# A change to a kernel

A Trainium2 kernel in Tile for eight cores. Each change is traced through the code before it is run; then its result is given, and at the end why.

## The inputs

From the reference program:

~~~python
D_MODEL = 1024
BATCH = 1
SEQ = 2048
DEPTH = 1
CTX_LEN = 256
GRID_W = 64
ROPE_THETA = 10000.0
Q_BLOCK = 128
LN_EPS = 1e-5
RMS_EPS = 1e-6
SUBLN_EPS = 1e-5
MLA_HEADS = 8
MLA_NOPE = 64
MLA_ROPE = 32
MLA_V = 64
MLA_Q_LORA = 384
MLA_KV_LORA = 256
MLA_WIDTH = MLA_HEADS * MLA_V
MLA_SCALE = (MLA_NOPE + MLA_ROPE) ** -0.5
DIFF_HEADS = 4
DIFF_HD = 64
DIFF_WIDTH = DIFF_HEADS * 2 * DIFF_HD
DIFF_SCALE = DIFF_HD ** -0.5
IN_SPLITS = (
    MLA_Q_LORA,
    MLA_KV_LORA,
    MLA_ROPE,
    MLA_WIDTH,
    DIFF_WIDTH,
    DIFF_WIDTH,
    DIFF_WIDTH,
    DIFF_WIDTH,
    2 * D_MODEL,
)
N_IN = sum(IN_SPLITS)
IN_OFFSETS = tuple(int(o) for o in np.cumsum(IN_SPLITS)[:-1])
ALPHA = (2 * DEPTH) ** 0.25
BETA = (8 * DEPTH) ** -0.25
kernel_name = "hybrid_mla_diffattn_dit_layer"
_drawn_inputs = setup_float32
def setup_float32(seed: int = 0) -> dict:
    key = jax.random.key(0)
    ks = jax.random.split(key, 20)
    nrm = lambda k, shape, s: jax.random.normal(k, shape, jnp.float32) * s
    L, D = DEPTH, D_MODEL
    return {
        "x": nrm(ks[0], (BATCH, SEQ, D), 1.0),
        "c": nrm(ks[1], (BATCH, D), 1.0),
        "ctx": nrm(ks[2], (BATCH, CTX_LEN, D), 1.0),
        "c_ctx": nrm(ks[3], (D,), 1.0),
        "w_mod": nrm(ks[4], (L, D, 3 * D), 0.5 * D ** -0.5),
        "b_mod": nrm(ks[5], (L, 3 * D), 0.01),
        "w_in": nrm(ks[6], (L, D, N_IN), D ** -0.5),
        "mla_q_norm": 1.0 + nrm(ks[7], (L, MLA_Q_LORA), 0.01),
        "mla_kv_norm": 1.0 + nrm(ks[8], (L, MLA_KV_LORA), 0.01),
        "w_uq": nrm(ks[9], (L, MLA_Q_LORA, MLA_HEADS * (MLA_NOPE + MLA_ROPE)), MLA_Q_LORA ** -0.5),
        "w_ukv": nrm(ks[10], (L, MLA_KV_LORA, MLA_HEADS * (MLA_NOPE + MLA_V)), MLA_KV_LORA ** -0.5),
        "diff_lambda": nrm(ks[11], (L, 4, DIFF_HD), 0.1),
        "diff_subln": 1.0 + nrm(ks[12], (L, 2 * DIFF_HD), 0.01),
        "w_oa": nrm(ks[13], (L, MLA_WIDTH, D), BETA * MLA_WIDTH ** -0.5),
        "w_ob": nrm(ks[14], (L, DIFF_WIDTH, D), BETA * DIFF_WIDTH ** -0.5),
        "w_out": nrm(ks[15], (L, D, D), BETA * D ** -0.5),
        "ln_g": 1.0 + nrm(ks[16], (L, D), 0.01),
        "ln_b": nrm(ks[17], (L, D), 0.01),
    }
def setup_float32(seed=0):
    import zlib
    import numpy as np
    out = dict(_drawn_inputs(seed))
    spreads = {}
    factors = {'ctx': 8.0,
     'c_ctx': 8.0,
     'b_mod': 8.0,
     'mla_q_norm': 8.0,
     'mla_kv_norm': 8.0,
     'w_uq': 8.0,
     'w_ukv': 6.794,
     'diff_lambda': 8.0,
     'diff_subln': 64.0,
     'w_oa': 6.748,
     'ln_g': 31.871,
     'ln_b': 32.84,
     'w_ob': 3.148}
    for name, (base, spread) in spreads.items():
        noise = np.random.default_rng([zlib.crc32(name.encode()), seed]).standard_normal(out[name].shape)
        drawn = base * np.exp(spread * noise) if base else spread * noise
        out[name] = __import__('jax').numpy.asarray(drawn.astype(out[name].dtype))
    for name, factor in factors.items():
        out[name] = (out[name] * factor).astype(out[name].dtype)
    return out
def setup_inputs():
    return {k: jnp.asarray(v).astype(jnp.bfloat16) for k, v in setup_float32(0).items()}
~~~

## The kernel

This version passes the check below. Parts that the changes do not touch are left out, as marked.

~~~python
import numpy as np
from contextlib import ExitStack
from concourse import mybir
import concourse.bass as bass
from concourse.kernels.custom_comms.mesh import tile_mesh_allgather_device, tile_mesh_alltoall_device
F32 = mybir.dt.float32
R32 = mybir.dt.float32r
BF = mybir.dt.bfloat16
ACT = mybir.ActivationFunctionType
ALU = mybir.AluOpType
AX = mybir.AxisListType
ALL = ("core_a", "core_b", "hbm")
GROUPS = [list(range(8))]
MLA_SCALE = 96.0 ** -0.5
DIFF_SCALE = 64.0 ** -0.5
ALPHA = 2.0 ** 0.25
def input_shard_spec():
    return {
        "x": (None, ALL, None),
        "w_mod": (None, None, ALL),
        "b_mod": (None, ALL),
    }
def _rope_rows(d_dim, half, tok):
    inv = 10000.0 ** (-np.arange(half, dtype=np.float64) / half)
    pos = [tok // 64, tok % 64]
    ang = np.zeros((d_dim, len(tok)))
    for d in range(d_dim):
        ang[d] = pos[d // (2 * half)] * inv[d % half]
    return np.cos(ang), np.sin(ang)
def _rope_perm(d_dim, half):
    p = np.zeros((d_dim, d_dim))
    for d in range(d_dim):
        if d % (2 * half) < half:
            p[d + half, d] = -1.0
        else:
            p[d - half, d] = 1.0
    return p
def kernel(tc, ins, outs):
# ... lines 39 to 43 left out
    for r in range(8):
# ... lines 45 to 47 left out
        td.append(np.tile(np.stack([cd, sd], 1)[:, :, None, :], (2, 1, 2, 1)))
        tq.append(np.tile(np.stack([cq_, sq_], 1), (4, 1, 1)))
# ... lines 50 to 57 left out
    E = mybir.EngineType
    with ExitStack() as st:
# ... lines 60 to 62 left out
        PE_ = tc.sbuf_pool(name="pe", bufs=1, side="right")
        pe = PE_.__enter__()
        WS = tc.sbuf_pool(name="wsm", bufs=3, side="right")
        wsm = WS.__enter__()
        PA = tc.sbuf_pool(name="pa", bufs=1, side="right")
        pa_ = PA.__enter__()
        psx = st.enter_context(tc.psum_pool(name="psx", bufs=1))
        PG = tc.psum_pool(name="psg0", bufs=7)
# ... lines 71 to 73 left out
        U = lambda f, *a: (lambda: f(*a))
        def gen(shape, dtype=F32, name="g"):
            return gen_pool[0].tile(shape, dtype, name=name, tag="g")
        def aux(shape, dtype=F32, name="x"):
            return psx.tile(shape, dtype, name=name, tag="x")
        def wtile(n, name="wg"):
            return wgp.tile([128, 8, n], BF, name=name, tag="wg")
        def stile(shape, name):
            return wsm.tile(shape, BF, name=name, tag="ws")
        def hold(t, src):
            nc.vector.tensor_copy(t, src)
        cin = per.tile([128, 2, 8], BF, name="cin")
        nc.sync.dma_start(out=cin[:, 0, :], in_=ins["c"][0].rearrange("(p k) -> p k", k=8))
        nc.sync.dma_start(out=cin[:, 1, :], in_=ins["c_ctx"].rearrange("(p k) -> p k", k=8))
        bm = per.tile([1, 384], BF, name="bm")
# ... lines 89 to 91 left out
        xo = per.tile([128, 2, 1024], BF, name="xo")
        nc.sync.dma_start(out=xo[:], in_=ins["x"][0].rearrange("(i p) d -> p i d", p=128))
        cstb = per.tile([128, 3, 128], BF, name="cstb")
        nc.sync.dma_start(out=cstb[:], in_=cst_d[:, :, :])
        idb, prd = cstb[:, 0, :], cstb[:, 1, :]
        co = pa_.tile([128, 2, 1024], BF, name="co")
        nc.sync.dma_start(out=co[:], in_=ins["ctx"][0].rearrange("(i p) d -> p i d", p=128))
        QTd = per.tile([128, 2176], BF, name="QTd")
        KTd = per.tile([128, 2304], BF, name="KTd")
        Vd = per.tile([128, 18, 129], BF, name="Vd")
        QT = per.tile([128, 2048], R32, name="QT")
        KT = per.tile([128, 2304], R32, name="KT")
        Vm = per.tile([128, 18, 65], BF, name="Vm")
        onf = pe.tile([128, 256], F32, name="onf")
        nc.gpsimd.memset(onf[:], 1.0)
        one4 = per.tile([1, 2, 2], BF, name="one4")
        nc.vector.memset(one4[:], 0.0)
        nc.vector.memset(one4[:, :, 0:1], 1.0)
        onesb = per.tile([128, 128], BF, name="onesb")
# ... lines 111 to 117 left out
        ones = pe.tile([128, 2], R32, name="ones")
        nc.vector.tensor_copy(ones[:], onf[:, 0:2])
        th = per.tile([128, 2, 8], F32, name="th")
        nc.scalar.activation(th[:], cin[:], ACT.Tanh, scale=0.5)
        s2 = per.tile([128, 2, 8], F32, name="s2")
        nc.vector.scalar_tensor_tensor(s2[:], th[:], 1.0, cin[:], op0=ALU.add, op1=ALU.mult)
        nc.vector.tensor_scalar(s2[:], s2[:], 0.5, None, op0=ALU.mult)
        sc = per.tile([128, 8, 2, 2], BF, name="sc")
# ... lines 126 to 132 left out
        for j in range(3):
            for k in range(8):
                nc.tensor.matmul(pm[:, j].rearrange("p v h -> p (v h)"), wm[:, k, j * 128:(j + 1) * 128], sc[:, k].rearrange("p v h -> p (v h)"), start=(k == 0), stop=False)
            nc.tensor.matmul(pm[:, j].rearrange("p v h -> p (v h)"), bm[0:1, j * 128:(j + 1) * 128], one4[:].rearrange("p v h -> p (v h)"), start=False, stop=True)
        m6 = per.tile([128, 3, 2], F32, name="m6")
        nc.vector.tensor_reduce(m6[:], pm[:], axis=AX.X, op=ALU.add)
        mod8 = per.tile([128, 8, 6], F32, name="mod8")
# ... lines 140 to 143 left out
        qnb = pe.tile([128, 5], BF, name="qnb")
        wc1 = stile([128, 8, 288], "wc1")
        wc2 = stile([128, 8, 384], "wc2")
        tabd = pe.tile([128, 2, 2, 256], BF, name="tabd")
        tabq = pe.tile([128, 2, 256], F32, name="tabq")
        wdk, wdq, wdv = wtile(512, "wdk"), wtile(512, "wdq"), wtile(512, "wdv")
        wukv = stile([128, 2, 8, 128], "wukv")
        wukvR = pe.tile([128, 2, 1024], R32, name="wukvR")
        wuqR = pe.tile([128, 3, 768], R32, name="wuqR")
        wcr = pe.tile([128, 2, 128], R32, name="wcr")
# ... lines 154 to 167 left out
        idf = per.tile([128, 128], F32, name="idf")
        nc.vector.tensor_copy(idf[:], idb)
        idr = per.tile([128, 128], R32, name="idr")
        nc.vector.tensor_copy(idr[:], idb)
        prq = pe.tile([128, 128], R32, name="prq")
        nc.vector.tensor_copy(prq[:], cstb[:, 2, :])
        xT = pa_.tile([128, 2, 8, 128], BF, name="xT")
        cT = pa_.tile([128, 2, 8, 128], BF, name="cT")
        pts_c = []
        for p in range(2):
            pt = gen([128, 8, 128], BF)
            for k in range(8):
                nc.tensor.transpose(pt[:, k, :], xo[:, p, k * 128:(k + 1) * 128], idb)
            nc.scalar.copy(xT[:, p], pt[:])
        for p in range(2):
            pt = gen([128, 8, 128], BF)
            for k in range(8):
                nc.tensor.transpose(pt[:, k, :], co[:, p, k * 128:(k + 1) * 128], idb)
            pts_c.append(pt)
        mod = per.tile([128, 24, 2], F32, name="mod")
        nc.vector.tensor_copy(mod[:].rearrange("p b v -> p (b v)"), mod8[:].rearrange("p r s -> p (r s)"))
        nc.vector.tensor_scalar(mod[:, 8:16, :], mod[:, 8:16, :], 1.0, None, op0=ALU.add)
        for p in range(2):
            nc.vector.tensor_copy(cT[:, p], pts_c[p][:])
        wcR = pa_.tile([128, 8, 672], R32, name="wcR")
        hr = pa_.tile([128, 8, 512], R32, name="hr")
        hball = per.tile([128, 8, 512], BF, name="hball")
        half = lambda t, k, o: t[:, k, o:o + 256].rearrange("p (a i) -> p a i", a=2)
        for k in range(8):
            nc.gpsimd.tensor_copy(wcR[:, k, 384:672], wc1[:, k, :])
            nc.vector.tensor_scalar(half(hr, k, 0), cT[:, :, k, :], mod[:, 8 + k, 1:2], mod[:, k, 1:2], op0=ALU.mult, op1=ALU.add)
            nc.scalar.activation(half(hr, k, 256), xT[:, :, k, :], ACT.Identity, scale=mod[:, 8 + k, 0:1], bias=mod[:, k, 0:1])
        for k in range(8):
            nc.vector.tensor_copy(wcR[:, k, 0:384], wc2[:, k, :])
        def warm(t, n):
            for i in range(n):
                nc.tensor.matmul(t[:], idb, xo[:, i % 2, 0:512], start=True, stop=True)
        warm(gen([128, 512]), 6)
        craw = pa_.tile([128, 2, 512], F32, name="craw")
        pkv = [gen([128, 512]) for _ in range(3)]
        for k in range(8):
            for t in range(3):
                lo = 384 + t * 128 if t < 2 else 544
                nc.tensor.matmul(pkv[t][:], wcR[:, k, lo:lo + 128], hr[:, k, :], start=(k == 0), stop=(k == 7))
        psr = gen([128, 4, 2])
        csqs = []
        for t in range(2):
            csq = wk.tile([128, 512], R32, name="csq", tag="w1")
            nc.scalar.activation(csq[:], pkv[t][:], ACT.Square)
            csqs.append(csq)
        nc.scalar.copy(KT[64:96, 0:256], pkv[2][96:128, 0:256])
        kraw = pa_.tile([128, 256], R32, name="kraw")
        nc.scalar.copy(kraw[:], pkv[2][:, 256:512])
        for k in range(8):
            nc.gpsimd.tensor_scalar(half(hball, k, 256), xT[:, :, k, :], mod[:, 8 + k, 0:1], mod[:, k, 0:1], op0=ALU.mult, op1=ALU.add)
        for t in range(2):
            nc.vector.tensor_copy(craw[:, t, :], pkv[t][:])
        qn = pe.tile([128, 5], F32, name="qn")
        nc.vector.tensor_copy(qn[:], qnb[:])
        cqR = pe.tile([128, 3, 256], R32, name="cqR")
        for i in range(4):
            for u in range(2):
                nc.tensor.matmul(psr[:, i, :], csqs[u][:, i * 128:(i + 1) * 128], ones[:], start=(u == 0), stop=(u == 1))
        prot = gen([128, 256])
        nc.tensor.matmul(prot[:], prq[:], kraw[:], start=True, stop=True)
        for k in range(8):
            nc.gpsimd.tensor_scalar(half(hball, k, 0), cT[:, :, k, :], mod[:, 8 + k, 1:2], mod[:, k, 1:2], op0=ALU.mult, op1=ALU.add)
        ka = pa_.tile([128, 256], F32, name="ka")
        kb = pa_.tile([128, 256], F32, name="kb")
        krs = pe.tile([128, 256], R32, name="krs")
        def rsqrt_steps(dst, src, n, eps, t):
            I32 = mybir.dt.int32
            v = nc.vector
            steps = []
            x = src
            if n is not None:
                x = t[1]
                steps.append(lambda: v.tensor_scalar(x, src, 1.0 / n, eps, op0=ALU.mult, op1=ALU.add))
            steps.append(lambda: v.tensor_scalar(dst.bitcast(I32), x.bitcast(I32), 1, None, op0=ALU.logical_shift_right))
            steps.append(lambda: v.tensor_scalar(dst.bitcast(I32), dst.bitcast(I32), -1, 0x5F3759DF, op0=ALU.mult, op1=ALU.add))
            for _ in range(3):
                steps.append(lambda: v.scalar_tensor_tensor(t[0], dst, -0.5, x, op0=ALU.mult, op1=ALU.mult))
                steps.append(lambda: v.tensor_tensor(t[0], t[0], dst, op=ALU.mult))
                steps.append(lambda: v.scalar_tensor_tensor(dst, t[0], 1.5, dst, op0=ALU.add, op1=ALU.mult))
            return steps
        def rsqrt(*a):
            for f in rsqrt_steps(*a):
                f()
        sK = pe.tile([64, 8, 256], BF, name="sK")
        sQ = pe.tile([64, 8, 256], BF, name="sQ")
        sV = pe.tile([128, 8, 2, 129], BF, name="sV")
        sMV = pe.tile([128, 8, 2, 65], BF, name="sMV")
        nc.gpsimd.memset(sV[:, :, :, 128:129], 1.0)
        nc.gpsimd.memset(sMV[:, :, :, 64:65], 2.0)
        def qk_mm(w, jj):
            pq_ = gen([128, 2, 256])
            for b in range(2):
                j = 2 * jj + b
                for k in range(8):
                    nc.tensor.matmul(pq_[:, b, :], w[:, k, j * 128:(j + 1) * 128], hball[:, k, 256:512], start=(k == 0), stop=(k == 7))
            qk = wk.tile([128, 2, 256], BF, name="qk", tag="w1")
            nc.scalar.copy(qk[:], pq_[:])
            return qk, jj
        def qk_rope(st_, dst, between=()):
            qk, jj = st_
            between = list(between) + [lambda: None] * 4
            pr = gen([128, 2, 256])
            nc.tensor.matmul(pr[:], prd, qk[:], start=True, stop=True)
            t1 = wk.tile([128, 2, 256], BF, name="t1", tag="w2")
            nc.vector.tensor_tensor(t1[:], qk[:], tabd[:, 0], op=ALU.mult)
            between[0]()
            t2 = wk.tile([128, 2, 256], BF, name="t2", tag="w3")
            nc.vector.tensor_tensor(t2[:], pr[:], tabd[:, 1], op=ALU.mult)
            between[1]()
            for o in range(2):
                nc.vector.tensor_tensor(dst[:, 4 * jj + o:4 * jj + o + 3:2, :], t1[64 * o:64 * o + 64], t2[64 * o:64 * o + 64], op=ALU.add)
                between[2 + o]()
        a0 = qk_mm(wdk, 0)
        rc6 = pe.tile([128, 3, 4], F32, name="rc6")
        nc.vector.tensor_scalar(rc6[:, 1], psr[:, :, 0], 1.0 / 256, 1e-6, op0=ALU.mult, op1=ALU.add)
        steps = rsqrt_steps(rc6[:, 2], rc6[:, 1], None, None, (rc6[:, 0],))
        a1 = qk_mm(wdk, 1)
        qk_rope(a0, sK, steps[0:4])
        b0 = qk_mm(wdq, 0)
        qk_rope(a1, sK, steps[4:8])
        b1 = qk_mm(wdq, 1)
        qk_rope(b0, sQ, steps[8:])
        dgs = []
        for i in range(4):
            dg = pa_.tile([128, 128], F32, name=f"dgr{i}")
            nc.vector.tensor_scalar(dg[:], idf[:], rc6[:, 2, i:i + 1], None, op0=ALU.mult)
            dgs.append(dg)
        def v_mm(t):
            pv = gen([128, 4, 128])
            for k in range(8):
                nc.tensor.matmul(pv[:].rearrange("p a b -> p (a b)"), hball[:, k, 256 + t * 128:384 + t * 128], wdv[:, k, :], start=(k == 0), stop=(k == 7))
            nc.scalar.copy(sV[:, 0::2, t, 0:128], pv[:])
            nc.scalar.copy(sV[:, 1::2, t, 0:128], pv[:])
        v_mm(0)
        qk_rope(b1, sQ)
        v_mm(1)
        for k in range(2):
            nc.gpsimd.tensor_copy(wukvR[:, k, 0:512].rearrange("p (h n) -> p h n", h=8), wukv[:, k, :, 0:64])
            nc.gpsimd.tensor_copy(wukvR[:, k, 512:1024].rearrange("p (h n) -> p h n", h=8), wukv[:, k, :, 64:128])
        for k in range(3):
            nc.gpsimd.tensor_copy(wuqR[:, k, 0:256].rearrange("p (h n) -> p h n", h=8), wuq[:, k, :, 64:96])
            nc.gpsimd.tensor_copy(wuqR[:, k, 256:768].rearrange("p (h n) -> p h n", h=8), wuq[:, k, :, 0:64])
        nc.scalar.copy(wcr[:], wukv[:, :, bass.ds(pid_act, 1), :].rearrange("p k o n -> p k (o n)"))
        pid_pe = nc.tensor.partition_id()
        pkc = gen([64, 256])
        for k in range(8):
            nc.tensor.matmul(pkc[:], wdk[:, k, bass.ds(pid_pe * 64, 64)], hball[:, k, 0:256], start=(k == 0), stop=(k == 7))
        nc.scalar.copy(KTd[0:64, 0:256], pkc[:])
        pv = gen([128, 2, 128])
        for i in range(2):
            for k in range(8):
                nc.tensor.matmul(pv[:, i, :], hball[:, k, i * 128:(i + 1) * 128], wdv[:, k, bass.ds((pid_pe // 2) * 128, 128)], start=(k == 0), stop=(k == 7))
        nc.scalar.copy(Vd[:, 0:2, 0:128], pv[:])
        def exchange(pairs):
            with tc.collective(replica_groups=GROUPS, shared_outs=[o for o, _ in pairs], sems=len(pairs)) as cc:
                for (o, i), sem in zip(pairs, cc.sems):
                    if len(i.shape) == 3:
                        cc.remote_dma_broadcast_einops(o, i, remote_sem=sem, rearrange="R p S f -> S p R f")
                    else:
                        cc.remote_dma_broadcast_einops(o, i, remote_sem=sem, repeat="R p f -> S p R f")
                for (o, _), sem in zip(pairs, cc.sems):
                    cc.wait_inc(sem, 16, acquire=[o])
        exchange([(KTd[0:64, 256:2304].rearrange("d (r i) -> d r i", r=8), sK[:]),
                  (QTd[0:64, 0:2048].rearrange("d (r i) -> d r i", r=8), sQ[:]),
                  (Vd[:, 2:18, :].rearrange("p (r t) d -> p r (t d)", r=8), sV[:].rearrange("p h t d -> p h (t d)"))])
        nc.vector.tensor_tensor(ka[96:128], kraw[96:128], tabq[96:128, 0, :], op=ALU.mult)
        nc.vector.tensor_tensor(kb[96:128], prot[96:128], tabq[96:128, 1, :], op=ALU.mult)
        nc.vector.tensor_tensor(krs[64:96], ka[96:128], kb[96:128], op=ALU.add)
        kax = per.tile([64, 1], F32, name="kax")
        kab = per.tile([64, 1], BF, name="kab")
        nc.vector.tensor_reduce(kax[:], KTd[0:64, 256:2304], axis=AX.X, op=ALU.max, apply_absolute_value=True)
        nc.vector.tensor_scalar(kab[:], kax[:], -1.01, None, op0=ALU.mult)
        def chunk(Q, rows, c):
            return Q[0:rows, 0:2048].rearrange("d (r p i) -> d p r i", r=8, p=2)[:, c // 2, 4 * (c % 2):4 * (c % 2) + 4, :]
        HD = dict(i=0, Q=QTd, K=KTd, mr=64, sr=128, V=Vd, dv=128, scale=DIFF_SCALE)
        HM = dict(i=1, Q=QT, K=KT, mr=96, sr=128, V=Vm, dv=64, scale=MLA_SCALE)
        nmax = per.tile([128, 2, 4, 4], R32, name="nmax")
        xmax = per.tile([128, 2, 5], F32, name="xmax")
        rcp = per.tile([128, 2, 1], F32, name="rcp")
        xmr = per.tile([128, 5], F32, name="xmr")
        nmr = per.tile([128, 4], F32, name="nmr")
        def max_piece(H, c, qt, g):
            nm, mx = nmax[:, H["i"], c], xmax[:, qt % 2]
            q0 = (4 * (c % 2) + qt) * 256 + (c // 2) * 128
            n = 512 if g < 4 else 256
            pm_ = gen([128, 512])
            nc.tensor.matmul(pm_[:, 0:n], H["Q"][0:H["mr"], q0:q0 + 128], H["K"][0:H["mr"], g * 512:g * 512 + n], start=True, stop=True)
            nc.vector.tensor_reduce(mx[:, g:g + 1], pm_[:, 0:n], axis=AX.X, op=ALU.max)
            if g == 4:
                nc.vector.tensor_reduce(nm[:, qt:qt + 1], mx, axis=AX.X, op=ALU.max, negate=True)
        def max_full(H, c):
            return [(0.26 if g < 4 else 0.13, U(max_piece, H, c, qt, g)) for qt in range(4) for g in range(5)] + [(0.3, U(max_end, H, c))]
        def max_bound(H, c):
            qa = wk.tile([64, 4, 128], BF, name="qa", tag="w2") if c == 0 else p2.tile([64, 4, 128], BF, name=f"qa{c}")
            fs["qa", c] = qa
            nc.scalar.activation(qa[:], chunk(H["Q"], 64, c), ACT.Abs)
        def max_bound2(H, c):
            qa, pb = fs["qa", c], gen([128, 4])
            for qt in range(4):
                nc.tensor.matmul(pb[:, qt:qt + 1], qa[:, qt, :], kab[:], start=True, stop=True)
            nm = nmax[:, H["i"], c]
            nc.vector.scalar_tensor_tensor(nm, pb[:], 60.0 / DIFF_SCALE, nm, op0=ALU.add, op1=ALU.min)
        def max_ctx(H, c, u):
            pm_ = gen([128, 2, 256])
            for i in range(2):
                q0 = (4 * (c % 2) + 2 * u + i) * 256 + (c // 2) * 128
                nc.tensor.matmul(pm_[:, i, :], H["Q"][0:H["mr"], q0:q0 + 128], H["K"][0:H["mr"], 0:256], start=True, stop=True)
            nc.vector.tensor_reduce(nmax[:, H["i"], c, 2 * u:2 * u + 2], pm_[:], axis=AX.X, op=ALU.max, negate=True)
        def max_end(H, c):
            nm = nmax[:, H["i"], c]
            ptm = gen([1, 4, 128])
            for qt in range(4):
                nc.tensor.matmul(ptm[:, qt, :], nm[:, qt:qt + 1], idr[:], start=True, stop=True)
            r = H["mr"]
            nc.scalar.copy(chunk(H["Q"], r + 1, c)[r:r + 1], ptm[:])
# ... lines 388 to 392 left out
        for i in range(4):
            nc.tensor.matmul(rkv[:, i * 128:(i + 1) * 128], onf[:, 0:128], dgs[i][:], start=True, stop=True)
        rkvs = wk.tile([128, 512], F32, name="rkvs", tag="w1")
        nc.scalar.copy(rkvs[:], rkv[:])
        csqq, pcs = [], []
        def cq_mm(t, k0, k1):
            if k0 == 0:
                pcs.append((aux if t == 2 else gen)([128, 256]))
            for k in range(k0, k1):
                nc.tensor.matmul(pcs[t][:], wcR[:, k, t * 128:(t + 1) * 128], hr[:, k, 256:512], start=(k == 0), stop=(k == 7))
            if k1 == 8:
                csq = wk.tile([128, 256], R32, name="csq", tag=("w2", "w1", "w3")[t])
                csqq.append(csq)
                nc.scalar.activation(csq[:], pcs[t][:], ACT.Square)
                if t == 2:
                    nc.vector.tensor_scalar(cqR[:, t, :], pcs[t][:], qn[:, t:t + 1], None, op0=ALU.mult)
                else:
                    nc.scalar.activation(cqR[:, t, :], pcs[t][:], ACT.Copy, scale=qn[:, t:t + 1])
        cq_mm(0, 0, 8)
# ... lines 412 to 415 left out
        ckv = pe.tile([128, 2, 512], R32, name="ckv")
# ... lines 417 to 422 left out
        PS = tc.sbuf_pool(name="ps", bufs=1, side="right")
        ps_ = PS.__enter__()
        sMK = ps_.tile([64, 8, 256], R32, name="sMK")
        sMQ = ps_.tile([96, 8, 256], R32, name="sMQ")
# ... lines 427 to 432 left out
        rq = ps_.tile([128, 1, 256], F32, name="rq")
        rq2 = ps_.tile([128, 3, 2], F32, name="rq2")
        def cq_sums():
            pq = gen([128, 2, 2])
            for i in range(2):
                for t in range(3):
                    nc.tensor.matmul(pq[:, i, :], csqq[t][:, i * 128:(i + 1) * 128], ones[:], start=(t == 0), stop=(t == 2))
            nc.vector.tensor_scalar(rq2[:, 1], pq[:, :, 0], 1.0 / 384, 1e-6, op0=ALU.mult, op1=ALU.add)
            rsqrt(rq2[:, 2], rq2[:, 1], None, None, (rq2[:, 0],))
            fs["dgq"] = [ps_.tile([128, 128], F32, name=f"dgq{i}") for i in range(2)]
            for i in range(2):
                nc.vector.tensor_scalar(fs["dgq"][i][:], idf[:], rq2[:, 2, i:i + 1], None, op0=ALU.mult)
        def cq_rsqrt():
            rqp = gen([128, 256])
            for i in range(2):
                nc.tensor.matmul(rqp[:, i * 128:(i + 1) * 128], onf[:, 0:128], fs["dgq"][i][:], start=True, stop=True)
            nc.scalar.copy(rq[:, 0, :], rqp[:])
        def mla_k(jj):
            pk = gen([128, 2, 256])
            for b in range(2):
                j = 2 * jj + b
                for k in range(2):
                    nc.tensor.matmul(pk[:, b, :], wukvR[:, k, j * 128:(j + 1) * 128], ckv[:, k, 256:512], start=(k == 0), stop=(k == 1))
            nc.scalar.copy(sMK[:, 4 * jj:4 * jj + 3:2, :], pk[0:64])
            nc.vector.tensor_copy(sMK[:, 4 * jj + 1:4 * jj + 4:2, :], pk[64:128])
        def mla_v(t):
            pv = gen([128, 8, 64])
            for k in range(2):
                nc.tensor.matmul(pv[:].rearrange("p a b -> p (a b)"), ckv[:, k, 256 + t * 128:384 + t * 128], wukvR[:, k, 512:1024], start=(k == 0), stop=(k == 1))
            nc.scalar.copy(sMV[:, :, t, 0:64], pv[:])
        def mla_kv_ctx():
            pkn = gen([128, 256])
            for k in range(2):
                nc.tensor.matmul(pkn[:], wcr[:, k, :], ckv[:, k, 0:256], start=(k == 0), stop=(k == 1))
            nc.scalar.copy(KT[0:64, 0:256], pkn[0:64, :])
            pvm = gen([128, 2, 64])
            for i in range(2):
                for k in range(2):
                    nc.tensor.matmul(pvm[:, i, :], ckv[:, k, i * 128:(i + 1) * 128], wcr[:, k, 64:128], start=(k == 0), stop=(k == 1))
            nc.scalar.copy(Vm[:, 0:2, 0:64], pvm[:])
        def mla_rope():
            pr_ = gen([128, 2, 256])
            for b in range(2):
                for k in range(3):
                    nc.tensor.matmul(pr_[:, b, :], wuqR[:, k, b * 128:(b + 1) * 128], cqR[:, k, :], start=(k == 0), stop=(k == 2))
            qs = ps_.tile([128, 2, 256], R32, name="qs")
            nc.vector.tensor_tensor(qs[:], pr_[:], rq[:].to_broadcast([128, 2, 256]), op=ALU.mult)
            ta = ps_.tile([128, 2, 256], F32, name="ta")
            for b in range(2):
                nc.gpsimd.tensor_tensor(ta[:, b, :], qs[:, b, :], tabq[:, 0, :], op=ALU.mult)
            fs["rope"] = qs, ta
        def mla_nope(jj):
            pn = gen([128, 2, 256])
            for b in range(2):
                j = 2 * jj + b
                for k in range(3):
                    nc.tensor.matmul(pn[:, b, :], wuqR[:, k, 256 + j * 128:384 + j * 128], cqR[:, k, :], start=(k == 0), stop=(k == 2))
            for o in range(2):
                nc.vector.tensor_tensor(sMQ[0:64, 4 * jj + o:4 * jj + o + 3:2, :], pn[64 * o:64 * o + 64], rq[64 * o:64 * o + 64].to_broadcast([64, 2, 256]), op=ALU.mult)
        def mla_rope_end():
            qs, ta = fs["rope"]
            prt = gen([128, 2, 256])
            nc.tensor.matmul(prt[:], prq[:], qs[:], start=True, stop=True)
            tb = ps_.tile([128, 2, 256], F32, name="tb")
            for b in range(2):
                nc.vector.tensor_tensor(tb[:, b, :], prt[:, b, :], tabq[:, 1, :], op=ALU.mult)
            for hh in range(4):
                nc.vector.tensor_tensor(sMQ[64:96, hh:hh + 5:4, :], ta[32 * hh:32 * hh + 32], tb[32 * hh:32 * hh + 32], op=ALU.add)
        def mla_exchange():
            exchange([(KT[64:96, 256:2304].rearrange("d (r i) -> d r i", r=8), krs[64:96]),
                      (KT[0:64, 256:2304].rearrange("d (r i) -> d r i", r=8), sMK[:]),
                      (Vm[:, 2:18, :].rearrange("p (r t) d -> p r (t d)", r=8), sMV[:].rearrange("p h t d -> p h (t d)")),
                      (QT[0:96, :].rearrange("d (r i) -> d r i", r=8), sMQ[:])])
        wgs = {}
        scr = per.tile([1, 16], BF, name="scr")
        def after(i, src):
            nc.sync.dma_start(out=scr[0:1, i:i + 1], in_=src)
        def gate_load(b):
            base = (672, 2720, 3232, 3744, 4256, 4768)[b]
            wgs[b] = wtile(512)
            nc.sync.dma_start(out=wgs[b][:], in_=w_in[:, :, base:base + 512])
# ... lines 514 to 519 left out
        gT = p2.tile([128, 8, 256], BF, name="gT")
        thT = p2.tile([128, 16, 256], BF, name="thT")
        def gate_unit(b, jj):
            box = {}
            def mm(i, k0):
                if "p" not in box:
                    box["p"] = aux([128, 2, 256])
                j = 2 * jj + i
                for k in range(k0, k0 + 4):
                    nc.tensor.matmul(box["p"][:, i, :], wgs[b][:, k, j * 128:(j + 1) * 128], hball[:, k, 256:512], start=(k == 0), stop=(k == 7))
            def end():
                pg, j0 = box["p"], b * 4 + 2 * jj
                if b < 2:
                    tg = wk.tile([128, 2, 256], BF, name="tg", tag="w2")
                    gg = wk.tile([128, 2, 256], BF, name="gg", tag="w3")
                    nc.scalar.activation(tg[:], pg[:], ACT.Tanh, scale=0.5)
                    nc.scalar.copy(gg[:], pg[:])
                    nc.gpsimd.tensor_tensor(tg[:], tg[:], gg[:], op=ALU.mult)
                    nc.gpsimd.tensor_tensor(gT[:, j0:j0 + 2, :], tg[:], gg[:], op=ALU.add)
                else:
                    nc.scalar.activation(thT[:, j0 - 8:j0 - 6, :], pg[:], ACT.Tanh, scale=0.5)
            def last():
                mm(1, 4)
                end()
            last.frees = True
            return [(0.5, U(mm, 0, 0)), (0.5, U(mm, 0, 4)), (0.5, U(mm, 1, 0)), (0.5, last)]
        sub = per.tile([128, 1], F32, name="sub")
        subb = per.tile([128, 1], BF, name="subb")
        nlam = per.tile([128, 1], F32, name="nlam")
        fo = woab = wout = lng = lnb = dl = gbc = og1 = st6 = mv = epst = None
        def open_last():
# ... lines 551 to 554 left out
            woab = fo.tile([128, 8, 1024], BF, name="woab")
            wout = fo.tile([128, 8, 1024], BF, name="wout")
            nc.sync.dma_start(out=subb[:], in_=ins["diff_subln"][0].rearrange("(p o) -> p o", o=1))
            lng = fo.tile([128, 1024], BF, name="lng")
            lnb = fo.tile([128, 1024], BF, name="lnb")
            nc.sync.dma_start(out=lng[:], in_=ins["ln_g"][0].partition_broadcast(128))
            nc.sync.dma_start(out=lnb[:], in_=ins["ln_b"][0].partition_broadcast(128))
            dl = fo.tile([128, 4, 64], BF, name="dl")
# ... lines 563 to 576 left out
            gbc = fo.tile([128, 1024], BF, name="gbc")
            og1 = fo.tile([128, 2, 8, 512], BF, name="og")
            st6 = fo.tile([128, 2, 6], F32, name="st6")
            mv = fo.tile([128, 6], F32, name="mv")
            epst = fo.tile([128, 1], F32, name="epst")
            nc.gpsimd.memset(epst[:], 1e-5 / ALPHA ** 2)
        def prep_lam():
            nc.vector.tensor_scalar(sub[:], subb[:], 0.5 * (1.0 - (0.8 - 0.6)), None, op0=ALU.mult)
            lp = fo.tile([128, 2, 64], F32, name="lp")
            nc.vector.tensor_tensor(lp[:], dl[:, 0::2, :], dl[:, 1::2, :], op=ALU.mult)
            ls = fo.tile([128, 2], F32, name="ls")
            nc.vector.tensor_reduce(ls[:], lp[:], axis=AX.X, op=ALU.add)
            le = fo.tile([128, 2], F32, name="le")
            nc.scalar.activation(le[:], ls[:], ACT.Exp)
            fs["le"] = le
        def prep_lam2():
            le = fs["le"]
            nc.vector.tensor_tensor(nlam[:], le[:, 1:2], le[:, 0:1], op=ALU.subtract)
            nc.vector.tensor_scalar(nlam[:], nlam[:], -(0.8 - 0.6), None, op0=ALU.add)
        def prep_wob(k):
            nc.gpsimd.tensor_scalar(woab[:, 4 + k, :], woab[:, 4 + k, :], sub[:], None, op0=ALU.mult)
        dg8 = p2.tile([128, 8, 128], BF, name="dg8")
        def prep_diag(j):
            nc.gpsimd.tensor_scalar(dg8[:, j, :], idb, mod[:, 16 + j, 0:1], 0.5 / ALPHA, op0=ALU.mult, op1=ALU.mult)
        def prep_gate(h):
            pgb = aux([128, 4, 128])
            for j in range(4):
                nc.tensor.matmul(pgb[:, j, :], onesb[:], dg8[:, 4 * h + j, :], start=True, stop=True)
            nc.scalar.copy(gbc[:, h * 512:(h + 1) * 512], pgb[:].rearrange("p a b -> p (a b)"))
        prep_gates = [U(prep_gate, 0), U(prep_gate, 1)]
        for f in prep_gates:
            f.frees = True
        def prep_wout(k):
            nc.gpsimd.tensor_tensor(wout[:, k, :], wout[:, k, :], gbc[:], op=ALU.mult)
        oDa = p2.tile([128, 16, 128], BF, name="oDa")
        oD = [oDa[:, 8 * p:8 * p + 8] for p in range(2)]
        oM = [p2.tile([128, 8, 64], BF, name=f"oM{p}") for p in range(2)]
        rD = [p2.tile([128, 8, 128], BF, name=f"rD{p}") for p in range(2)]
        rM = [p2.tile([128, 8, 64], BF, name=f"rM{p}") for p in range(2)]
        def norm_d(p):
            od = fo.tile([128, 4, 128], F32, name="od")
            nc.vector.scalar_tensor_tensor(od[:], rD[p][:, 1::2, :], nlam[:], rD[p][:, 0::2, :], op0=ALU.mult, op1=ALU.add)
            sq = fo.tile([128, 4, 128], F32, name="sq")
            nc.vector.tensor_tensor(sq[:], od[:], od[:], op=ALU.mult)
            ms = fo.tile([128, 4], F32, name="ms")
            nc.vector.tensor_reduce(ms[:], sq[:], axis=AX.X, op=ALU.add)
            mt = fo.tile([128, 3, 4], F32, name="mt")
            rsqrt(mt[:, 2], ms[:], 128.0, 1e-5, (mt[:, 0], mt[:, 1]))
            odn = fo.tile([128, 4, 128], BF, name=f"odn{p}")
# ... lines 626 to 628 left out
        def trans(p, m):
            if m == 0:
                fs["oT", p] = fo.tile([128, 8, 128], BF, name=f"oT{p}")
            oT = fs["oT", p]
            ptt = gen([128, 4, 128], BF)
            lo = 4 - 4 * m
            for t in range(4):
                src = fs["odn", p][:, t, :] if m == 0 else rM[p][:, 2 * t:2 * t + 2, :].rearrange("p a b -> p (a b)")
                nc.tensor.transpose(ptt[:, t, :], src, idb)
            nc.vector.tensor_tensor(oT[:, lo:lo + 4, :], ptt[:], gT[:, lo:lo + 4, p * 128:(p + 1) * 128], op=ALU.mult)
        def branch(p, m, h):
            box = {}
            lo = 4 - 4 * m
            def mm(j):
                if j == 0:
                    box["p"] = gen([128, 4, 128])
                    if (m, h) == (0, 0):
                        fs["ub", p] = fo.tile([128, 8, 128], BF, name=f"ub{p}")
                        fs["uT", p] = fo.tile([128, 8, 128], BF, name=f"uT{p}")
                oT, pa = fs["oT", p], box["p"]
                dc = (h * 4 + j) * 128
                for k in range(4):
                    nc.tensor.matmul(pa[:, j, :], woab[:, lo + k, dc:dc + 128], oT[:, lo + k, :], start=(k == 0), stop=(k == 3))
                if j < 3:
                    return
                ub, uT = fs["ub", p], fs["uT", p]
                hs = slice(h * 4, h * 4 + 4)
                if m == 0:
                    nc.vector.scalar_tensor_tensor(ub[:, hs, :], thT[:, 8 + h * 4:12 + h * 4, p * 128:(p + 1) * 128], 1.0, pa[:], op0=ALU.add, op1=ALU.mult)
                else:
                    ua = fo.tile([128, 4, 128], BF, name="ua")
                    nc.vector.scalar_tensor_tensor(ua[:], thT[:, hs, p * 128:(p + 1) * 128], 1.0, pa[:], op0=ALU.add, op1=ALU.mult)
                    nc.vector.tensor_tensor(uT[:, hs, :], ua[:], ub[:, hs, :], op=ALU.add)
            return [(0.27, U(mm, j)) for j in range(4)]
        def zx(p, h):
            fs["z", h] = gen([128, 512])
            nc.tensor.matmul(fs["z", h][:], idb, xo[:, p, h * 512:(h + 1) * 512], start=True, stop=False)
        def zhalf(p, h):
            def mm(j):
                pz = fs["z", h]
                nc.tensor.matmul(pz[:], fs["uT", p][:, j, :], wout[:, j, h * 512:(h + 1) * 512], start=False, stop=(j == 7))
                if j == 7:
                    nc.vector.bn_stats(out=st6[:, h, :], in_=pz[:])
            return [(0.27, U(mm, j)) for j in range(8)]
        def lnorm(p, fast):
            nc.vector.bn_aggr(out=mv[:, 0:2], in_=st6[:])
            if fast:
                nc.scalar.activation(mv[:, 2:3], mv[:, 1:2], ACT.Sqrt, bias=epst[:])
            else:
                rsqrt(mv[:, 3:4], mv[:, 1:2], 1.0, 1e-5 / ALPHA ** 2, (mv[:, 4:5], mv[:, 5:6]))
            zn = [fo.tile([128, 512], BF, name=f"zn{p}{h}") for h in range(2)]
            t = [fo.tile([128, 512], F32, name="zt0"), fo.tile([128, 512], BF if fast else F32, name=f"zt1{p}")]
# ... lines 681 to 687 left out
            if fast:
                nc.vector.tensor_tensor(t[1][:], t[1][:], g[:, 512:1024], op=ALU.mult)
                nc.vector.tensor_tensor(zn[1][:], t[1][:], b[:, 512:1024], op=ALU.add)
            else:
                nc.vector.scalar_tensor_tensor(t[1][:], z1[:], mean, g[:, 512:1024], op0=ALU.subtract, op1=ALU.mult)
                nc.vector.scalar_tensor_tensor(zn[1][:], t[1][:], rstd, b[:, 512:1024], op0=ALU.mult, op1=ALU.add)
            fs["zn", p] = zn
        def send(cc, p, og):
            for h in range(2):
                cc.remote_dma_broadcast_einops(og[h], fs["zn", p][h][:], remote_sem=cc.sems[h], repeat="R p f -> S p R f")
            for h in range(2):
                cc.wait_inc(cc.sems[h], 16, acquire=[og[h]])
        def store(p, og):
            o4 = out[0].rearrange("(r a i) d -> a i r d", r=8, a=2)[p]
            for h in range(2):
                nc.sync.dma_start(out=o4[:, :, h * 512:(h + 1) * 512], in_=og[h])
        def send0():
            og = fs["og"] = [wtile(512, f"og{h}")[:] for h in range(2)]
            with tc.collective(replica_groups=GROUPS, shared_outs=og, sems=2) as cc:
                send(cc, 0, og)
        chunks = [(HD, c) for c in range(4)] + [(HM, c) for c in range(4)]
        ptr = p2.tile([128, 2, 128], BF, name="ptr")
        okf = p2.tile([128, 4, 4], BF, name="okf")
# ... lines 711 to 713 left out
        def scores(H, c, kt, i):
            if i < 4 * 18 or i % 3 < 2:
                ps = pst.tile([128, 4, 128], F32, name="ps")
            else:
                ps = (gen if i < 5 * 18 + 12 else aux)([128, 4, 128])
            nc.tensor.matmul(ps[:], H["K"][0:H["sr"], kt * 128:(kt + 1) * 128], chunk(H["Q"], H["sr"], c), start=True, stop=True)
            pt = pp.tile([128, 4, 128], BF, name="pt")
            nc.scalar.activation(pt[:], ps[:], ACT.Exp, scale=H["scale"])
            return pt
        def accumulate(H, po, pt, kt):
            per_bank = 4 // len(po)
            for qt in range(4):
                nc.tensor.matmul(po[qt // per_bank][:, qt % per_bank, :], pt[:, qt, :], H["V"][:, kt, :],
                                 start=(kt == 0 and qt % per_bank == 0), stop=(kt == 17), skip_group_check=True)
        def finish(H, c, po):
            dv, n = H["dv"], po[0].shape[1]
            rc = wk.tile([128, 4, 1], F32, name="rc")
            o = (oD if dv == 128 else oM)[c // 2]
            for bk in range(len(po)):
                b = slice(bk * n, (bk + 1) * n)
                r = 4 * (c % 2) + bk * n
                nc.vector.reciprocal(rc[:, b, :], po[bk][:, :, dv:dv + 1])
                if bk:
                    for j in range(n):
                        nc.scalar.activation(o[:, r + j, :], po[bk][:, j, 0:dv], ACT.Copy, scale=rc[:, bk * n + j, :])
                else:
                    nc.vector.tensor_tensor(o[:, r:r + n, :], po[bk][:, :, 0:dv], rc[:, b, :].to_broadcast([128, n, dv]), op=ALU.mult)
            if H["i"] == 0:
                nc.vector.tensor_scalar(okf[:, c, :], rc[:, :, 0], 1e20, None, op0=ALU.is_lt)
        def s_kt(i):
            n, kt = steps_[i]
            H, c = chunks[n]
            pts[i] = scores(H, c, kt, i)
        def pv_kt(i):
            n, kt = steps_[i]
            H, c = chunks[n]
            if kt == 0:
                nb = 1 if H["dv"] == 64 else 2
                pos[n] = [psa.tile([128, 4 // nb, H["dv"] + 1], F32, name="po") for _ in range(nb)]
            po = pos[n]
            accumulate(H, po, pts.pop(i), kt)
            if kt == 17:
                finish(H, c, po)
        flg = {}
        def flag(lo, hi):
            w = (hi - lo) * 4
            pf = gen([1, w])
            nc.tensor.matmul(pf[:], onesb[:, 0:1], okf[:, lo:hi, :].rearrange("p a b -> p (a b)"), start=True, stop=True)
            fs_ = p2.tile([1, 2], F32, name=f"fs{lo}")
            nc.vector.tensor_reduce(fs_[:, 0:1], pf[:], axis=AX.X, op=ALU.add)
            fi = p2.tile([1, 1], mybir.dt.int32, name=f"fi{lo}")
            nc.vector.tensor_scalar(fi[:], fs_[:, 0:1], 128.0 * w - 0.5, None, op0=ALU.is_lt)
            flg[lo] = fi
        def redo(lo, hi):
            v = nc.values_load(flg[lo][0:1, 0:1], min_val=0, max_val=1)
            with tc.If(v > 0):
                with tc.For_i(2 * lo, 2 * hi, 1) as i:
                    off = (i // 4) * 128 + ((i // 2) % 2) * 1024 + (i % 2) * 512
                    for qt in range(2):
                        for g in range(5):
                            n = 512 if g < 4 else 256
                            pm_ = gen([128, 512])
                            nc.tensor.matmul(pm_[:, 0:n], QTd[0:64, bass.ds(off + qt * 256, 128)], KTd[0:64, g * 512:g * 512 + n], start=True, stop=True)
                            nc.vector.tensor_reduce(xmr[:, g:g + 1], pm_[:, 0:n], axis=AX.X, op=ALU.max)
                        nc.vector.tensor_reduce(nmr[:, qt:qt + 1], xmr[:], axis=AX.X, op=ALU.max, negate=True)
                    ptm = gen([1, 2, 128])
                    for qt in range(2):
                        nc.tensor.transpose(ptm[:, qt, :], nmr[:, qt:qt + 1], idf[:])
                    qc = lambda r0, r1: QTd[r0:r1, bass.ds(off, 512)].rearrange("d (r p i) -> d p r i", r=2, p=2)[:, 0]
                    nc.vector.tensor_copy(qc(64, 65), ptm[:])
                    po = gen([128, 2, 129])
                    for kt in range(18):
                        ps = aux([128, 2, 128])
                        nc.tensor.matmul(ps[:], KTd[:, kt * 128:(kt + 1) * 128], qc(0, 128), start=True, stop=True)
                        nc.scalar.activation(ptr[:], ps[:], ACT.Exp, scale=DIFF_SCALE)
                        for qt in range(2):
                            nc.tensor.matmul(po[:, qt, :], ptr[:, qt, :], Vd[:, kt, :], start=(kt + qt == 0), stop=(kt == 17), skip_group_check=True)
                    nc.vector.reciprocal(rcp[:], po[:, :, 128:129])
                    nc.vector.tensor_tensor(oDa[:, bass.ds(2 * i, 2), :], po[:, :, 0:128], rcp[:].to_broadcast([128, 2, 128]), op=ALU.mult)
        def run(pieces):
            for _, f in pieces:
                f()
        def spread_over(pieces, lo, hi, slots):
            total = sum(c for c, _ in pieces) + 1e-9
            at = 0.0
            for c, f in pieces:
                slots[min(hi - 1, lo + int((hi - lo) * at / total))].append(f)
                at += c
        def run_slot(n, kt):
            for f in slots[n][kt]:
                f()
        whole = lambda pieces: (sum(c for c, _ in pieces), U(run, pieces))
        Z = lambda f, *a: [(0.0, U(f, *a))]
        S3 = 18
        slots = [[[] for _ in range(S3)] for _ in range(8)]
        every = [slots[n][q] for n in range(8) for q in range(S3)]
        for n in range(3):
            H, c = chunks[n + 1]
            spread_over(Z(max_bound, H, c), 4, 5, slots[n])
            spread_over([(0.3, U(max_ctx, H, c, 0)), (0.3, U(max_ctx, H, c, 1)), (0.3, U(max_bound2, H, c)), (0.3, U(max_end, H, c))], 8, 15, slots[n])
        mla_prep = [cq_sums, U(mla_v, 0), U(mla_v, 1), mla_kv_ctx, cq_rsqrt, mla_rope, U(mla_nope, 0), U(mla_nope, 1), mla_rope_end, mla_exchange, open_last]
        spread_over([(1.0, f) for f in mla_prep], 1, 12, slots[0])
        maxima = []
        for c in range(4):
            *pieces, end = max_full(HM, c)
            maxima += pieces[:4] + ends + pieces[4:] if c else pieces
            ends = [end]
        inner = [every[i] for i in range(S3, 4 * S3 - 1) if i % S3 > 1]
        spread_over(maxima, 0, len(inner), inner)
        spread_over(ends, 2, 3, slots[4])
        gates = [[] for _ in every]
        spread_over([p for b in (1, 4, 5) for jj in range(2) for p in gate_unit(b, jj)] + [(0.4, f) for f in prep_gates] + [p for jj in range(2) for p in gate_unit(3, jj)], 6, 4 * S3 + 2, gates)
        for n in range(1, 5):
            b = n * S3 + 1
            fs_b = [f for q in range(b - 1, b + 2) if q < len(every) for f in gates[q]]
            ends = [i for i, f in enumerate(fs_b) if getattr(f, "frees", False)]
            cut = ends[0] + 1 if ends else len(fs_b)
            gates[b - 1], gates[b], gates[b + 1] = [], fs_b[:cut], fs_b[cut:]
        for q, g in enumerate(gates):
            for i, f in enumerate(g):
                every[q].insert(2 * i + 1, f)
        spread_over([(1, U(prep_diag, j)) for j in range(8)], 2, S3, slots[1])
        spread_over([(1, prep_lam), (1, prep_lam2)] + [(1, U(prep_wob, k)) for k in range(4)], 5, 12, slots[2])
        spread_over([(1, U(prep_wout, k)) for k in range(8)], 4, S3, slots[3])
        spread_over([whole(gate_unit(b, jj)) for b in (2, 0) for jj in range(2)], 12, S3 + 10, slots[4] + slots[5])
        spread_over(Z(flag, 0, 4), 3, 4, slots[4])
        spread_over(Z(redo, 0, 4) + Z(exchange, [(rD[p][:], oD[p]) for p in range(2)]), 7, 8, slots[4])
        spread_over(Z(norm_d, 0), 13, 14, slots[4])
        spread_over(Z(norm_d, 1), 3, 4, slots[5])
        spread_over(Z(trans, 0, 0), 9, 10, slots[5])
        spread_over(branch(0, 0, 0) + branch(0, 0, 1), 11, S3, slots[5])
        spread_over(Z(exchange, [(rM[0][:], oM[0][:])]), 1, 2, slots[6])
        spread_over(Z(trans, 0, 1), 5, 6, slots[6])
        spread_over(branch(0, 1, 0) + branch(0, 1, 1) + [(0.3, U(zx, 0, 0)), (0.3, U(zx, 0, 1))] + zhalf(0, 0) + zhalf(0, 1), 6, 15, slots[6])
        spread_over(Z(trans, 1, 0) + Z(lnorm, 0, False) + Z(send0), 16, 17, slots[6])
        spread_over(branch(1, 0, 0) + branch(1, 0, 1), 7, 17, slots[7])
        s_kt(0)
        s_kt(1)
        mla_k(0)
        mla_k(1)
        for i, (n, kt) in enumerate(steps_):
            if n >= 4:
                run_slot(n, kt)
            for a in ((2,) if n < 4 else (2, 3) if kt % 2 == 0 else ()):
                if i + a < len(steps_):
                    s_kt(i + a)
            if n < 4:
                run_slot(n, kt)
            if i:
                pv_kt(i - 1)
        pv_kt(len(steps_) - 1)
        nc.scalar.activation(mv[:, 5:6], epst[:], ACT.Sqrt)
        exchange([(rM[1][:], oM[1][:])])
        for h in range(2):
            fs["z", h] = pst.tile([128, 512], F32, name="ps")
        for i in range(5):
            for h in range(2):
                nc.tensor.matmul(fs["z", h][:], idb, xo[:, 1, h * 512:(h + 1) * 512], start=True, stop=(i < 4))
        after(11, rM[1][0:1, 7, 63:64])
        store(0, fs["og"])
        og = [og1[:, h] for h in range(2)]
        with tc.collective(replica_groups=GROUPS, shared_outs=og, sems=2) as cc:
            trans(1, 1)
            for h in range(2):
                run(branch(1, 1, h))
            for h in range(2):
                run(zhalf(1, h))
            lnorm(1, True)
            send(cc, 1, og)
        store(1, og)
~~~

## The check

Each version is built for the chip and then run in the instruction-level simulator with its race detector on. The run must end, and the outputs must be finite and agree with the reference within bounds. A version can fail by a data race, a semaphore race, a deadlock, NaN or inf, wrong values, a read of memory that it has not written, or a refusal by the build. The simulator fills memory that was never written with NaN and refuses most reads of bytes that still belong to an earlier tile. Tile gives a tile its slot at its first write; tiles of one tag take their slots in the order in which the code first writes them, while other ready work may be reordered; a deadlock over slots is found when the kernel is built.

## Change 1, to the kernel above

~~~diff
--- before.py
+++ after.py
@@ -225,11 +225,6 @@
         qn = pe.tile([128, 5], F32, name="qn")
         nc.vector.tensor_copy(qn[:], qnb[:])
         cqR = pe.tile([128, 3, 256], R32, name="cqR")
-        for i in range(4):
-            for u in range(2):
-                nc.tensor.matmul(psr[:, i, :], csqs[u][:, i * 128:(i + 1) * 128], ones[:], start=(u == 0), stop=(u == 1))
-        prot = gen([128, 256])
-        nc.tensor.matmul(prot[:], prq[:], kraw[:], start=True, stop=True)
         for k in range(8):
             nc.gpsimd.tensor_scalar(half(hball, k, 0), cT[:, :, k, :], mod[:, 8 + k, 1:2], mod[:, k, 1:2], op0=ALU.mult, op1=ALU.add)
         ka = pa_.tile([128, 256], F32, name="ka")
@@ -283,6 +278,11 @@
                 nc.vector.tensor_tensor(dst[:, 4 * jj + o:4 * jj + o + 3:2, :], t1[64 * o:64 * o + 64], t2[64 * o:64 * o + 64], op=ALU.add)
                 between[2 + o]()
         a0 = qk_mm(wdk, 0)
+        for i in range(4):
+            for u in range(2):
+                nc.tensor.matmul(psr[:, i, :], csqs[u][:, i * 128:(i + 1) * 128], ones[:], start=(u == 0), stop=(u == 1))
+        prot = gen([128, 256])
+        nc.tensor.matmul(prot[:], prq[:], kraw[:], start=True, stop=True)
         rc6 = pe.tile([128, 3, 4], F32, name="rc6")
         nc.vector.tensor_scalar(rc6[:, 1], psr[:, :, 0], 1.0 / 256, 1e-6, op0=ALU.mult, op1=ALU.add)
         steps = rsqrt_steps(rc6[:, 2], rc6[:, 1], None, None, (rc6[:, 0],))
@@ -820,15 +820,24 @@
             ends = [end]
         inner = [every[i] for i in range(S3, 4 * S3 - 1) if i % S3 > 1]
         spread_over(maxima, 0, len(inner), inner)
-        spread_over(ends, 2, 3, slots[4])
+        spread_over(ends, 1, 2, slots[4])
         gates = [[] for _ in every]
         spread_over([p for b in (1, 4, 5) for jj in range(2) for p in gate_unit(b, jj)] + [(0.4, f) for f in prep_gates] + [p for jj in range(2) for p in gate_unit(3, jj)], 6, 4 * S3 + 2, gates)
-        for n in range(1, 5):
+        tail_ = [gates[q].pop() for q in range(4 * S3 + 1, 4 * S3 - 8, -1) if gates[q]][:2]
+        gates[4 * S3 + 1] = tail_[::-1]
+        for n in range(1, 4):
             b = n * S3 + 1
-            fs_b = [f for q in range(b - 1, b + 2) if q < len(every) for f in gates[q]]
-            ends = [i for i, f in enumerate(fs_b) if getattr(f, "frees", False)]
-            cut = ends[0] + 1 if ends else len(fs_b)
-            gates[b - 1], gates[b], gates[b + 1] = [], fs_b[:cut], fs_b[cut:]
+            segs = [[]]
+            for q in range(b - 4, b + 2):
+                for f in gates[q]:
+                    segs[-1].append(f)
+                    if getattr(f, "frees", False):
+                        segs.append([])
+                gates[q] = []
+            at = max(range(len(segs)), key=lambda i: len(segs[i]))
+            gates[b - 3] = [f for sg in segs[:at] for f in sg]
+            gates[b] = segs[at]
+            gates[b + 1] = [f for sg in segs[at + 1:] for f in sg]
         for q, g in enumerate(gates):
             for i, f in enumerate(g):
                 every[q].insert(2 * i + 1, f)
@@ -844,7 +853,7 @@
         spread_over(branch(0, 0, 0) + branch(0, 0, 1), 11, S3, slots[5])
         spread_over(Z(exchange, [(rM[0][:], oM[0][:])]), 1, 2, slots[6])
         spread_over(Z(trans, 0, 1), 5, 6, slots[6])
-        spread_over(branch(0, 1, 0) + branch(0, 1, 1) + [(0.3, U(zx, 0, 0)), (0.3, U(zx, 0, 1))] + zhalf(0, 0) + zhalf(0, 1), 6, 15, slots[6])
+        spread_over(branch(0, 1, 0) + branch(0, 1, 1) + [(0.3, U(zx, 0, 0)), (0.3, U(zx, 0, 1))] + zhalf(0, 0) + zhalf(0, 1), 7, 15, slots[6])
         spread_over(Z(trans, 1, 0) + Z(lnorm, 0, False) + Z(send0), 16, 17, slots[6])
         spread_over(branch(1, 0, 0) + branch(1, 0, 1), 7, 17, slots[7])
         s_kt(0)
~~~

### Trace

1. The diff in order.
 - Hunk 1 removes the `psr` and `prot` matmuls from their place before the `ka`/`kb`/`krs` tiles.
 - Hunk 2 puts them back after `a0 = qk_mm(wdk, 0)`. It touches PSUM tag "g" (7 slots), wk tag "w1", and the tiles `csqs`, `ones`, `kraw`, `prq`.
 - Hunk 3 moves the last `max_end` from slots[4][2] to slots[4][1].
 - Hunk 3 also adds `tail_`, which pops from `gates[73]` down to `gates[65]` and fills `gates[73]`.
 - Hunk 3 replaces the regrouping of gate pieces at the chunk borders, now for n = 1, 2, 3 (tag "x" of `psx`, one bank).
 - Hunk 4 starts the branch/zhalf pieces of slots[6] at 7 instead of 6.

2. Moved matmuls, tag "w1". `csqs` holds two "w1" tiles, and `nc.scalar.copy(qk[:], pq_[:])` now comes before their readers in code order. Can the copy starve the matmuls that would free a slot? The number of buffers of `wk` is in a left-out line. If it is 2, the qk copy waits for a `csq` release, which needs the `psr` matmuls. Those need `csqs`, `ones` and a "g" slot. Their "g" turn follows the first write of `pq_`, and of data that write needs only `wdk` and `hball`, besides a "g" slot. The `psr` matmuls are thus ready while the copy waits, so no cycle closes.

3. Moved matmuls, tag "g" and readers. The first-write order becomes pkv×3, a0's `pq_`, psr, prot. The pkv tiles are freed by the Square, scalar copy and `craw` copy instructions, none of which needs `qk`. The first reader of `psr` is `rc6[:, 1]`, placed right after the moved block; `prot` is read only by `kb` after the exchange. Both reads follow their writers in code, so Tile orders them. Within `psr`, each i finishes u=0 and u=1 before the next `start`, so clearing the bank's bits breaks no open sum. This hunk holds.

4. `spread_over(ends, 1, 2, slots[4])`. `ends` here is `[max_end(HM, 3)]`. The HM maxima pieces sit in `inner`, which stops at `every[70]`; slots[4][1] is `every[73]`. All `nmax` columns are written earlier, and row 96 of chunk 3 is first read by the scores of chunk 7. The order is intact.

5. Where the gate pieces sit. The list is 6 units of 4 pieces (24 × 0.5 = 12), two prep_gates (0.8), and 2 units of b=3 (8 × 0.5 = 4). That is 34 pieces with a total of 16.8, spread from lo=6 to hi=74, so 68/16.8 = 4.0476 slots per unit of cost. First trips: at 0 → 6; 0.5 → 8; 1.0 → 10; 1.5 → 12. Middle: the prep_gates at 12.0 → 6+int(48.57) = 54, and 12.4 → 6+int(50.19) = 56. Unit b=3, jj=0: 12.8 → 57, 13.3 → 59, 13.8 → 61, 14.3 → 63. Unit b=3, jj=1: 14.8 → 6+int(59.90) = 65; 15.3 → 6+int(61.93) = 67; 15.8 → 6+int(63.95) = 69; 16.3 → 6+int(65.98) = 71.

6. The pops. `tail_ = [gates[q].pop() for q in range(4 * S3 + 1, 4 * S3 - 8, -1) if gates[q]][:2]` runs q = 73, 72, ..., 65. Does the slice limit the popping, or only what is kept? The comprehension is evaluated completely before `[:2]`. Non-empty lists are q = 71, 69, 67 and 65, one piece each, so four pops happen:
 - q=71: `last`, which is mm(1,4) and `end`
 - q=69: `mm(1, 0)`
 - q=67: `mm(0, 4)`
 - q=65: `mm(0, 0)`
 The slice keeps the first two. `gates[73] = [mm(1, 0), last]`. The pieces `mm(0, 0)` and `mm(0, 4)` are in no list any more; nothing puts them back.

7. What the unit b=3, jj=1 now does. `mm(1, 0)` finds "p" not in `box` and takes `aux([128, 2, 256])`, a full 2 KiB bank. It writes only `box["p"][:, 1, :]` for k=0..3 with `start=True` at k=0; `last` adds k=4..7 to the same half. Then `end()` has b=3, not below 2, so it runs `nc.scalar.activation(thT[:, j0 - 8:j0 - 6, :], pg[:], ACT.Tanh, scale=0.5)` over all of `pg`, columns 0..511. Columns 0..255 were written by no instruction under this tile. Does another line write them? Only `mm(0, ...)` addresses `[:, 0, :]`, and both its pieces are lost. A matmul's `start` clears bits, not data, as the Trainium skill's PSUM page states, so it gives those bytes no fresh value. The single "x" slot earlier held the full-bank tile of unit b=3, jj=0, so its bytes remain there. The simulator refuses most reads of bytes that still belong to an earlier tile.

8. Regrouping at n = 1, 2, 3. n=1 takes q = 15..20, holding pieces at 16, 18 and 20; the last has `frees`, and all three go to `gates[19]`. n=2 takes q = 33..38: pieces at 34 and 36 (the second frees) go to 37, and the one at 38 opens a unit and stays at 38. n=3 takes 51..56: the freeing piece at 52 goes to 55, and both prep_gates go to 56. Order is kept and nothing is lost; `prep_wout` starts at every[58], after `gbc` is written. None of these ranges reaches 65..73, so this loop does not restore the dropped pieces.

9. Slots[6] start at 7. `trans(0, 1)` is at 5, and `branch(0, 1, 0)` begins at 7, after it; `lnorm` at 16 still follows the zhalf pieces, whose range ends before 15. No producer is overtaken.

10. Weighing. The moved matmuls, the earlier `max_end` and the later branch start all close. The pop of four pieces with two kept is fixed Python arithmetic, so on every schedule the Tanh of gate block b=3, jj=1 reads half a PSUM tile never written under that tile. Had the read been allowed, `thT[:, 6, :]` would carry the wrong gate, but the read comes first. The forecast is a refused read of unwritten or stale bytes at that activation.

Verdict before the run: it reads memory that it has not written, or goes out of bounds (chance of passing: 3 in 100).

### Result

The version read memory that it had not written, or went out of bounds.

~~~text
concourse.bass_interp.WorkerFailure: Worker process crashed during simulation: 1 (exit code 1), 2 (exit code 1), 3 (exit code 1), 4 (exit code 1), 5 (exit code 1), 6 (exit code 1), 7 (exit code 1), 8 (exit code 1)
Worker 1 raised RuntimeError: Attempt to read data for psum tensor x_2046 (id: 233) accessed memory that's potentially conflicting with
- x_1802 (line 78, id: 192)
(The other workers' errors are in this exception's `raised`, and on stderr.)
~~~

## Trying a fix

Steps 6 and 7 found it: x_2046 is the half-written `aux` tile of unit b=3, jj=1; x_1802, from line 78, is an earlier tag "x" tile. The repair must limit the indices before popping, so that only two pieces move and no piece is lost.

~~~diff
--- before.py
+++ after.py
@@ -824,5 +824,5 @@
         gates = [[] for _ in every]
         spread_over([p for b in (1, 4, 5) for jj in range(2) for p in gate_unit(b, jj)] + [(0.4, f) for f in prep_gates] + [p for jj in range(2) for p in gate_unit(3, jj)], 6, 4 * S3 + 2, gates)
-        tail_ = [gates[q].pop() for q in range(4 * S3 + 1, 4 * S3 - 8, -1) if gates[q]][:2]
+        tail_ = [gates[q].pop() for q in [q for q in range(4 * S3 + 1, 4 * S3 - 8, -1) if gates[q]][:2]]
         gates[4 * S3 + 1] = tail_[::-1]
         for n in range(1, 4):
~~~

Only slots 71 and 69 are popped, so `mm(0, 0)` stays at 65, `mm(0, 4)` at 67, and `mm(1, 0)` with `last` run at 73. Both halves are written before the Tanh. The one "x" slot stays held until 73, but the next printed taker comes after that. The remaining risk is a fault in the later part of the run that the early crash hid; the traced orders there look sound. Chance of passing: 90 in 100.

The patched version passed the check.

The run confirms the cause as far as the simulator reaches; the patched version was not run on a chip. The patch cures the fault: both halves of the tile are written again before the Tanh. It adds no ordering instruction and keeps the move of the last two pieces to slot 73. The other hunks were tested only together, and no second place to mend shows in the printed code.

## Why change 1 failed

What decides the case is that the simulator refuses most reads of bytes that still belong to an earlier tile; the rule comes from the stated check. Before the change no gate piece was popped, and the regrouping put back each piece that it took out, so `end()` always followed four `mm` calls, the fourth of them inside `last`.

A chip's result would be wrong too: by the code, columns 0 to 255 would feed stale data into `thT`. This was not run.

The trace in hindsight. The forecast was right, and steps 6 and 7 decided it. Recounted: total cost 16.8, 68 slots, pieces at 65, 67, 69 and 71, as written; the border regrouping covers 15 to 20, 33 to 38 and 51 to 56 and keeps its pieces. Step 2 leaned on the left-out buffer count of `wk`. The first result settles that the build accepts the moved `psr` and `prot` matmuls. The patched version, which keeps them, passes, so the moves judged in steps 2, 3, 4 and 9 hold together in the simulator.

To carry over. When a schedule edit pops work pieces from lists inside a comprehension and then slices the result, count pops against pieces put back, and check that every part of a tile its last piece reads is still written.
